# Two-layer hybrid of gated convolution, state-space mixer, linear recurrence and feed-forward networks

A Trainium2 kernel in raw Bass, and a series of changes to it. Each change is traced through the code, then its result is given.

The kernel streams weight pieces through an eight-slot ring, and each piece is split into a high and a low part so that three matmuls stand for one fp32 product. The scalar engine makes the high parts, Pool or the vector engine makes the low parts, and the tensor engine accumulates in the PSUM banks `A[0]` to `A[3]` and `B`. Norms go round the engines: squares on the scalar engine, sums on the tensor engine, the mean on the vector engine, the power on Pool, and `spread_scale` back into `A[3]`. State-space groups 1 to 6 run in hardware loops, with groups 0 and 7 outside them. Every order between engines, and most orders inside the vector engine, comes from counting semaphores such as `pieces_done`, `operand_ready`, `sums_ready` and `dve_steps`.

## The inputs

The reference program's inputs, by name, type and shape:

~~~text
x: float32 [1, 256, 1024]
mix_pre_g: float32 [1, 1024]
w_in: float32 [1, 1024, 10272]
gate_b: float32 [1, 2048]
glu_b: float32 [1, 2048]
conv_dw_w: float32 [1, 31, 1024]
conv_dw_b: float32 [1, 1024]
conv_ln_g: float32 [1, 1024]
conv_ln_b: float32 [1, 1024]
conv_pw_w: float32 [1, 1024, 1024]
conv_pw_b: float32 [1, 1024]
ssm_conv_w: float32 [1, 4, 4096]
ssm_conv_b: float32 [1, 4096]
dt_bias: float32 [1, 32]
a_log: float32 [1, 32]
d_skip: float32 [1, 32]
ssm_norm_g: float32 [1, 2048]
ssm_out_w: float32 [1, 2048, 1024]
w_out: float32 [1, 1024, 1024]
mix_post_g: float32 [1, 1024]
ffn_pre_g: float32 [1, 1024]
w_gate_up: float32 [1, 1024, 5632]
w_down: float32 [1, 2816, 1024]
ffn_post_g: float32 [1, 1024]
norm1_g_2: float32 [1, 1024]
w_in_2: float32 [1, 1024, 3584]
lru_conv_w_2: float32 [1, 4, 1024]
lru_conv_b_2: float32 [1, 1024]
lru_wa_2: float32 [1, 16, 64, 64]
lru_ba_2: float32 [1, 1024]
lru_wx_2: float32 [1, 16, 64, 64]
lru_bx_2: float32 [1, 1024]
lru_lambda_2: float32 [1, 1024]
sc_conv_w_2: float32 [1, 3, 512]
w_out_2: float32 [1, 1536, 1024]
norm2_g_2: float32 [1, 1024]
w_up_2: float32 [1, 1024, 6144]
ffn_conv_w_2: float32 [1, 3, 6144]
w_down_2: float32 [1, 3072, 1024]
final_g_2: float32 [1024]
~~~

## The kernel

This version passes the check below. Parts that the changes do not touch are left out, as marked.

~~~python
from contextlib import ExitStack
import numpy as np
import concourse.bass as bass
from concourse import mybir
F32 = mybir.dt.float32
F32R = mybir.dt.float32r
ALU = mybir.AluOpType
ACT = mybir.ActivationFunctionType
P = 128
T = 256
D = 1024
KD = D // P
TT = T // P
PIECE = 8 * P
RING = 8
LEAD = 6
PAIRS = RING // 2
CONV_K = 31
PAD = CONV_K - 1
GROUPS = 8
HEADS = 32
HPG = HEADS // GROUPS
HD = 64
D_INNER = 2 * D
SSM_K = 4
FFN = 2816
KF = FFN // P
D_LRU = 1024
D_SC = 512
KSC = D_SC // P
LRU_K = 4
SC_K = 3
FFN2 = 3 * D
KF2 = FFN2 // P
FFN_K = 3
RMS_EPS = 1e-6
LN_EPS = 1e-5
RG_C = 8.0
# ... lines 39 to 44 left out
IN_AT, OUT_AT = (0, 1, 3, 4, 6, 7), (2, 5)
# ... lines 46 to 55 left out
PIECES = DOWN2 + KF2
# ... lines 57 to 59 left out
PARAMS = [("mix_pre_g", KD), ("glu_b", 2 * KD), ("conv_dw_w", KD * CONV_K), ("conv_dw_b", KD),
# ... lines 61 to 66 left out
AT = {}
NPAR = 0
# ... lines 69 to 71 left out
STAGED_MIX = KD
STAGED_FFN1 = STAGED_MIX + 2 * KD
STAGED_SC = STAGED_FFN1 + KF + KD
STAGED_LRU = STAGED_SC + KSC
class Count:
    def __init__(self, sem):
        self.sem, self.n, self.turn = sem, 0, None
    def value(self):
        return self.n if self.turn is None else self.n + self.per * self.turn
    def up(self, instruction):
        instruction.then_inc(self.sem, 1)
        self.n += 1
        return self.value()
    def enter(self, turn, per):
        self.turn, self.per, self.start = turn, per, self.n
    def leave(self, turns):
        assert self.n - self.start == self.per, (self.n - self.start, self.per)
        self.n, self.turn = self.start + self.per * turns, None
def hybrid_kernel(nc, x_in, weights, params_in, w_dt, lru_w, consts, out):
    cs_dram = nc.dram_tensor("cs_dram", [HEADS + HPG, T], F32).ap()
    stack = ExitStack()
    with stack:
        def sb(name, shape, dt=F32, scope=stack):
            return scope.enter_context(nc.sbuf_tensor(name, shape, dt))
        def sem(name):
            return stack.enter_context(nc.semaphore(name))
        raw = sb("raw", [P, RING, PIECE])
        w_hi = sb("w_hi", [P, RING, PIECE], F32R)
        w_lo = sb("w_lo", [P, RING, PIECE], F32R)
        x = sb("x", [P, KD, T])
        h_hi = sb("h_hi", [P, KD, T], F32R)
        h_lo = sb("h_lo", [P, KD, T], F32R)
        par = sb("par", [P, NPAR])
        cst = sb("cst", [P, 5 * P])
        half = sb("half", [P, TT])
        zero = sb("zero", [P, P], F32R)
        mean = sb("mean", [P, T])
        moment = sb("moment", [P, TT])
        scale = sb("scale", [P, TT])
        stage = sb("stage", [P, 2, T])
        stage2 = sb("stage2", [P, 2, T])
        ident = cst[:, 0:P]
        ones = cst[:, P:2 * P]
        mask = cst[:, 2 * P:5 * P]
        s1 = ExitStack()
        v = sb("v", [P, KD, PAD + T], scope=s1)
        acc = sb("acc", [P, KD, T], scope=s1)
        s1.close()
        s2 = ExitStack()
        conv_hi = sb("conv_hi", [P, KD, T], F32R, s2)
        conv_lo_pad = sb("conv_lo_pad", [P, KD * PAD], scope=s2)
        conv_lo = sb("conv_lo", [P, KD, T], F32R, s2)
# ... lines 124 to 162 left out
        s6.close()
        xp, rg = sq_wide, m_wide
        A = [stack.enter_context(nc.psum_tensor(f"A{i}", [P, 512], F32)) for i in range(4)]
        B = stack.enter_context(nc.psum_tensor("B", [P, 4, 512], F32))
        sums = A[3][:, 0:TT]
        rstd = A[3][:, T:2 * T]
        A_SUMS, B_SUMS = (A[0], A[1]), (B[:, 0, :], B[:, 1, :])
        def acc_out(m):
            return B[:, m // 2, (m % 2) * T:(m % 2 + 1) * T]
        loaded = [sem(f"loaded{i}") for i in range(PAIRS)]
        x_loaded, const_loaded = sem("x_loaded"), sem("const_loaded")
        hi_ready, lo_ready, pieces_done = sem("hi_ready"), sem("lo_ready"), sem("pieces_done")
        pad_ready = sem("pad_ready")
        squares_ready, sums_ready = sem("squares_ready"), sem("sums_ready")
        mean_ready, scale_ready, rstd_ready = sem("mean_ready"), sem("scale_ready"), sem("rstd_ready")
        staged, stage_hi, operand_ready = sem("staged"), sem("stage_hi"), sem("operand_ready")
        act_steps, dve_steps = sem("act_steps"), sem("dve_steps")
        dt_raw_ready, dt_raw_used, cs_ready, tok_psum, scale_read = (
            sem("dt_raw_ready"), sem("dt_raw_used"), sem("cs_ready"), sem("tok_psum"), sem("scale_read"))
        gates_ready = sem("gates_ready")
        dt_abs, dt_exp = sem("dt_abs"), sem("dt_exp")
        cs_stored, csrow_loaded = sem("cs_stored"), sem("csrow_loaded")
        gate_ready, pairs_drained, drained = sem("gate_ready"), sem("pairs_drained"), sem("drained")
        conv_ready, silu_ready = sem("conv_ready"), sem("silu_ready")
        cb_ready, cb_used, xt_ready, xdt_ready = sem("cb_ready"), sem("cb_used"), sem("xt_ready"), sem("xdt_ready")
        seg_ready, dec_ready, m_ready, y_ready, yz_ready = (
            sem("seg_ready"), sem("dec_ready"), sem("m_ready"), sem("y_ready"), sem("yz_ready"))
        ysq_ready, ynhi_ready, yn_ready = (
            sem("ysq_ready"), sem("ynhi_ready"), sem("yn_ready"))
# ... lines 192 to 199 left out
        def col(name, c, n=1):
            return par[:, AT[name] + c:AT[name] + c + n]
        def dcol(name, c):
            return par[:, bass.ds(c + AT[name], 1)]
# ... lines 204 to 228 left out
        def _(pool):
# ... lines 230 to 234 left out
            def rsqrt(n):
                pool.wait_ge(mean_ready, n)
                nc.gpsimd.tensor_tensor(scale[:, :], moment[:, :], half[:, :], ALU.pow).then_inc(scale_ready, 1)
            def split_lo(p, turn=0):
                s = p % RING
                pool.wait_ge(hi_ready, p + 1 + 8 * turn)
                nc.gpsimd.tensor_tensor(w_lo[:, s, :], raw[:, s, :], w_hi[:, s, :].bitcast(F32),
                                        ALU.subtract).then_inc(lo_ready, 1)
# ... lines 243 to 250 left out
            with pool.Fori(0, GROUPS - 2) as i:
                for n in range(8):
                    split_lo(LOOP0 + n + LEAD, i)
                    if n == 5:
                        rsqrt(i + 3)
            for p in range(GATES0, UP1):
                split_lo(p + LEAD)
                if p == GATES0 + 5:
                    rsqrt(GROUPS + 1)
                if p == GATES0 + 11:
                    rsqrt(10)
            for n in range(11, 15):
                rsqrt(n)
            pool.wait_ge(lo_ready, LRUX0 + LEAD)
            for p in range(LRUX0, OUT2):
                split_lo(p + LEAD)
            for n in range(15, 17):
                rsqrt(n)
        @block.tensor
        def _(pe):
            mm = nc.tensor.matmul
            def tile(slot, j, hi, lo, dst, first, last, free=False):
                wh = w_hi[:, slot, j * P:(j + 1) * P]
                wl = w_lo[:, slot, j * P:(j + 1) * P]
                mm(dst, wh, lo, start=first, stop=False, skip_group_check=free)
                mm(dst, wh, hi, start=False, stop=False, skip_group_check=free)
                return mm(dst, wl, hi, start=False, stop=last, skip_group_check=free)
            def chunk_piece(p, turn, dst, hi, lo, operand=None):
                pe.wait_ge(lo_ready, p + 1 + 8 * turn)
                for k in range(KD):
                    if operand is not None:
                        pe.wait_ge(operand_ready, operand + k + 1)
                    ins = tile(p % RING, k, hi[:, k, :], lo[:, k, :], dst, k == 0, k == KD - 1)
                ins.then_inc(pieces_done, 1)
            def clear_accumulators():
                for b in range(4):
                    mm(B[:, b, :], zero[:, :], zero[:, :].unsqueeze(1).to_broadcast([P, 4, P]), start=True,
                       stop=False, skip_group_check=True)
            def square_sums(src, n0, banks=None):
                order = [(t, c) for c in range(KD) for t in range(TT)] if banks else \
                    [(t, c) for t in range(TT) for c in range(KD)]
                for t, c in order:
                    if t == 0:
                        pe.wait_ge(squares_ready, n0 + c + 1)
                    dst = banks[t][:, 0:1] if banks else sums[:, t:t + 1]
                    ins = mm(dst, src[:, c, t * P:(t + 1) * P], ones[:, 0:1], start=c == 0, stop=c == KD - 1)
                ins.then_inc(sums_ready, 1)
            def spread_scale(n):
                pe.wait_ge(scale_ready, n)
                for t in range(TT):
                    ins = mm(rstd[:, t * P:(t + 1) * P], scale[:, t:t + 1].to_broadcast([P, P]), ident, start=True,
                             stop=True)
                ins.then_inc(rstd_ready, 1)
            pe.wait_ge(const_loaded, 48)
            square_sums(acc, 0, A_SUMS)
            spread_scale(1)
            for c in range(KD):
                for j in range(2):
                    if c >= 2:
                        pe.wait_ge(pairs_drained, c - 1)
                    chunk_piece(GLU0 + 2 * c + j, 0, A[2 * (c % 2) + j][:, 0:T], h_hi, h_lo, 0 if c + j == 0 else None)
                if c == 0:
                    for k in range(KD):
                        pe.wait_ge(operand_ready, k + 1)
                        ins = mm(B[0:HEADS, 0, 0:T], wdt[:, k, :], acc[:, k, :], start=k == 0, stop=k == KD - 1)
                    ins.then_inc(dt_raw_ready, 1)
            pe.wait_ge(dt_raw_used, 1)
# ... lines 318 to 325 left out
            ins.then_inc(tok_psum, 1)
            def ring_bank(o):
                return A[o % 3][:, 0:T]
            def single(p, o, turn=0, g=0):
                if o >= 3:
                    pe.wait_ge(drained, o - 2 + 6 * g)
                chunk_piece(p, turn, ring_bank(o), h_hi, h_lo)
            for o in range(6):
                single(SSM0 + o, o)
            def cb(g):
                pe.wait_ge(silu_ready, 4 * g + 2)
                pe.wait_ge(scale_read, g + 1)
                mm(A[3][:, 0:T], gb[:, 0, 0:P], gb[:, 1, :], start=True, stop=True)
                mm(A[3][:, T:T + P], gb[:, 0, P:T], gb[:, 1, P:T], start=True, stop=True).then_inc(cb_ready, 1)
            def x_transposes(g):
                pe.wait_ge(silu_ready, 4 * g + 4)
# ... lines 342 to 355 left out
            def y_sums(g):
                pe.wait_ge(ysq_ready, g + 1)
                for t in range(TT):
                    for c in range(2):
                        ins = mm(sums[:, t:t + 1], ysq[:, c, t * P:(t + 1) * P], ones[:, 0:1],
                                 start=c == 0, stop=c == 1)
                ins.then_inc(sums_ready, 1)
            def y_scale(g):
                spread_scale(g + 2)
            def out_piece(p, turn, g, c):
                pe.wait_ge(lo_ready, p + 1 + 8 * turn)
                pe.wait_ge(yn_ready, 2 * g + c + 1)
                for m in range(KD):
                    ins = tile(p % RING, m, yn_hi[:, c, :], yn_lo[:, c, :], acc_out(m), False, False, True)
                ins.then_inc(pieces_done, 1)
            chain = {1: cb, 2: x_transposes, 3: y_products, 4: y_sums, 5: y_scale}
            def group_turn(g, base, t):
                for s in range(6):
                    single(base + IN_AT[s], 6 + s, t, g)
                    if s in (1, 3):
                        out_piece(base + OUT_AT[s // 2], t, g - 1, s // 2)
                    if s in chain:
                        chain[s](g)
# ... lines 379 to 382 left out
            with pe.Fori(0, GROUPS - 2) as i:
                group_turn(i + 1, LOOP0, i)
            g = GROUPS - 1
            for s in range(2 * KD):
                single(GATES0 + s + (s >= 2) + (s >= 4), 6 * GROUPS + s)
                if s in (1, 3):
                    out_piece(GATES0 + OUT_AT[s // 2], 0, g - 1, s // 2)
                if s in chain:
                    chain[s](g)
                if s == 7:
                    pe.wait_ge(scale_read, GROUPS + 1)
                    pe.wait_ge(conv_sum_ready, 1)
                    for c in range(KD):
                        ins = mm(A[3][:, 0:T], ones, acc[:, c, :], start=c == 0, stop=c == KD - 1)
                    ins.then_inc(sums_ready, 1)
                if s == 10:
                    square_sums(v, KD)
                if s == 11:
                    spread_scale(10)
            out_piece(TAIL0, 0, g, 0)
            out_piece(TAIL0 + 1, 0, g, 1)
            for m in range(KD):
                if m < 3:
                    pe.wait_ge(drained, 6 * GROUPS + 2 * KD - 2 + m)
                else:
                    pe.wait_ge(mix_drained, m - 2)
                chunk_piece(PW0 + m, 0, ring_bank(64 + m), conv_hi, conv_lo, KD if m == 0 else None)
            for m in range(KD):
                if m < 3:
                    pe.wait_ge(mix_drained, KD - 2 + m)
                else:
                    pe.wait_ge(squares_ready, 2 * KD + m - 2)
                chunk_piece(MIX0 + m, 0, ring_bank(72 + m), h_hi, h_lo, 2 * KD if m == 0 else None)
            square_sums(sq_wide, 2 * KD, B_SUMS)
            spread_scale(11)
            square_sums(sq_wide, 3 * KD, B_SUMS)
            spread_scale(12)
            def up_pair(base, j, turn, read=None, n=None, first_operand=None):
                for half_ in range(2):
                    if n is not None:
                        pe.wait_ge(read, n)
                    chunk_piece(base + 2 * j + half_, turn, A[j % 2 * 2 + half_][:, 0:T], h_hi, h_lo,
                                first_operand if half_ == 0 else None)
            up_pair(UP1, 0, 0, first_operand=3 * KD)
            up_pair(UP1, 1, 0)
            for j in range(2, 4):
                up_pair(UP1, j, 0, staged, STAGED_FFN1 + j - 1)
            with pe.Fori(1, UP1_TURNS) as i:
                for j in range(4):
                    up_pair(UP1, j, i, staged, i * 4 + (STAGED_FFN1 + j - 1))
            for j in range(UP1_TURNS * 4, KF):
                up_pair(UP1, j, 0, staged, STAGED_FFN1 + j - 1)
# ... lines 435 to 448 left out
            for n in range(DOWN1_REST * KD):
                p = DOWN1 + 2 * KD + n // 8
                m, k = n // DOWN1_REST, n % DOWN1_REST
                if n % 8 == 0:
                    pe.wait_ge(lo_ready, p + 1)
                if m == 0:
                    pe.wait_ge(operand_ready, done1 + 2 * KD + k + 1)
                ins = tile(p % RING, n % 8, hid_hi[:, 2 * KD + k, :], hid_lo[:, 2 * KD + k, :], acc_out(m),
                           False, False, True)
                if n % 8 == 7:
                    ins.then_inc(pieces_done, 1)
            square_sums(sq_wide, 4 * KD, A_SUMS)
            spread_scale(13)
            square_sums(sq_wide, 5 * KD, A_SUMS)
            spread_scale(14)
            ops = done1 + KF
            def block_gates(c):
                pe.wait_ge(xp_ready, c + 1)
                if c == 0:
                    pe.wait_ge(lru_w_loaded, 16)
                if c >= 2:
                    pe.wait_ge(bd_drained, c - 1)
                mm(B[:, 2 * (c % 2), 0:T], bd[:, c, 0, :], xp[:, c, 0:T], start=True, stop=True)
                mm(B[:, 2 * (c % 2) + 1, 0:T], bd[:, c, 1, :], xp[:, c, 0:T], start=True,
                   stop=True).then_inc(bd_ready, 1)
            for c in range(KD):
                if c >= 3:
# ... lines 476 to 531 left out
        def _(act):
            F = nc.scalar.activation
            own = Count(act_steps)
            def split_hi(p, turn=0):
                if p >= PIECES:
                    return
                s = p % RING
                if p % 2 == 0:
                    act.wait_ge(loaded[s // 2], 16 * (p // RING + 1) + 16 * turn)
                if p >= RING:
                    act.wait_ge(pieces_done, p + 1 - RING + 8 * turn)
                F(w_hi[:, s, :], raw[:, s, :], ACT.Copy).then_inc(hi_ready, 1)
            def split_stage(n, dst, turn=0, per=0):
                act.wait_ge(staged, n + 1 + per * turn)
                F(dst, stage[:, n % 2, :], ACT.Copy).then_inc(stage_hi, 1)
            act.wait_ge(x_loaded, 16)
            for c in range(KD):
                F(acc[:, c, :], x[:, c, :], ACT.Square).then_inc(squares_ready, 1)
            for p in range(2):
                split_hi(p)
            for k in range(KD):
                act.wait_ge(staged, k + 1)
                F(h_hi[:, k, :], acc[:, k, :], ACT.Copy).then_inc(stage_hi, 1)
            for p in range(2, LEAD):
                split_hi(p)
# ... lines 557 to 578 left out
            def load_csrow(g):
                at = slice(g * HPG, (g + 1) * HPG) if isinstance(g, int) else bass.ds(g * HPG, HPG)
                src = cs_dram[at, :]
                act.dma_start(csrow[:, :, :], src.partition_broadcast(P)).then_inc(csrow_loaded, 16)
            def drain_input(s, g, p, turn):
                act.wait_ge(pieces_done, p + 1 + 8 * turn)
# ... lines 585 to 588 left out
            def ring(o):
                return A[o % 3][:, 0:T]
# ... lines 591 to 595 left out
            def silu_bc(g):
                for j in (0, 1):
                    act.wait_ge(conv_ready, 4 * g + (j + 1))
                    F(gb[:, j, :], gb[:, j, :], ACT.Silu).then_inc(silu_ready, 1)
# ... lines 600 to 612 left out
            def decays(g):
                F(dec[:, :, :], dec[:, :, :], ACT.Exp, scale=-1.0).then_inc(dec_ready, 1)
            def y_squares(g):
                act.wait_ge(yz_ready, g + 1)
                F(ysq[:, :, :], y[:, :, :], ACT.Square).then_inc(ysq_ready, 1)
            def yn_high(g):
                act.wait_ge(scale_read, g + 2)
                F(yn_hi[:, :, :], y[:, :, :], ACT.Copy).then_inc(ynhi_ready, 1)
            act.wait_ge(scale_read, 1)
            exponents(0)
            def group_turn(g, base, t, at, count):
                left = list(range(count))
                def split():
                    if left:
                        split_hi(base + left.pop(0) + LEAD, t)
                silu_bc(g)
                split()
                drain_input(0, g, base + at[0], t)
                silu_x(g)
                split()
                drain_input(1, g, base + at[1], t)
                decays(g)
                split()
                if count == 8:
                    split()
                drain_input(2, g, base + at[2], t)
                split()
                drain_input(3, g, base + at[3], t)
                split()
                if count == 8:
                    split()
                y_squares(g)
                drain_input(4, g, base + at[4], t)
                exponents(g + 1)
                split()
                yn_high(g)
                drain_input(5, g, base + at[5], t)
                while left:
                    split()
# ... lines 652 to 658 left out
            silu_bc(g)
            def conv_operand(c):
                act.wait_ge(conv_norm, c + 1)
                if c >= 2:
                    act.wait_ge(operand_ready, KD + c - 1)
                n = own.up(F(stage[:, c % 2, :], acc[:, c, :], ACT.Silu, bias=col("conv_ln_b", c)))
                act.wait_ge(act_steps, n)
                F(conv_hi[:, c, :], stage[:, c % 2, :], ACT.Copy).then_inc(stage_hi, 1)
            for s in range(2 * KD):
                p = GATES0 + s + (s >= 2) + (s >= 4)
# ... lines 669 to 672 left out
                    silu_x(g)
                if s == 1:
                    decays(g)
                if s in (1, 3):
                    split_hi(p + 1 + LEAD)
                if s == 3:
                    y_squares(g)
                if s == 6:
                    yn_high(g)
                if s == 9:
                    for c in range(KD):
                        act.wait_ge(centred, c + 1)
                        F(v[:, c, 0:T], acc[:, c, :], ACT.Square).then_inc(squares_ready, 1)
                if s >= 12:
                    conv_operand(2 * s - 24)
                    conv_operand(2 * s - 23)
            split_hi(TAIL0 + LEAD)
            split_hi(TAIL0 + 1 + LEAD)
            act.wait_ge(drained, 6 * GROUPS + 2 * KD)
            for h in range(2):
                F(gates[:, h * KD:(h + 1) * KD, :], gates[:, h * KD:(h + 1) * KD, :], ACT.Sigmoid).then_inc(gates_ready, 1)
            staged_n = KD
            for m in range(KD):
                split_hi(PW0 + m + LEAD)
                split_stage(staged_n + m, h_hi[:, m, :])
            staged_n += KD
            def copy_and_square(src, dst_copy, dst_square):
                if dst_copy is not None:
                    F(dst_copy, src, ACT.Copy).then_inc(act_steps, 1)
                    own.n += 1
                F(dst_square, src, ACT.Square).then_inc(squares_ready, 1)
            for m in range(KD):
                split_hi(MIX0 + m + LEAD)
                act.wait_ge(pieces_done, MIX0 + m + 1)
                copy_and_square(A[(72 + m) % 3][:, 0:T], m_wide[:, m, :], sq_wide[:, m, 0:T])
            def residual_squares(n):
                for c in range(KD):
                    act.wait_ge(x_new, n + c + 1)
                    F(sq_wide[:, c, 0:T], x[:, c, :], ACT.Square).then_inc(squares_ready, 1)
            residual_squares(0)
            for k in range(KD):
# ... lines 714 to 799 left out
            def gelu2(n, b):
                act.wait_ge(conv2_ready, n + 1)
                F(tap[0][:, b, :], tap[0][:, b, :], ACT.Gelu_apprx_tanh).then_inc(gelu_ready, 1)
            def ffn2_pair(j, i, first=False):
                p = UP2 + 2 * j
                b = j % 2
# ... lines 806 to 831 left out
        def _(dve):
            V = nc.vector
            own = Count(dve_steps)
            def after(value):
                dve.wait_ge(dve_steps, value)
            def split_lo(p, turn=0):
                if p >= PIECES:
                    return
                s = p % RING
                dve.wait_ge(hi_ready, p + 1 + 8 * turn)
                V.tensor_tensor(w_lo[:, s, :], raw[:, s, :], w_hi[:, s, :].bitcast(F32), ALU.subtract).then_inc(lo_ready, 1)
            def operand_low(n, src, hi, lo):
                dve.wait_ge(stage_hi, n + 1)
                V.tensor_tensor(lo, src, hi.bitcast(F32), ALU.subtract).then_inc(operand_ready, 1)
            def mean_of(n, count, eps, banks=None):
                dve.wait_ge(sums_ready, n)
                if banks:
                    V.tensor_scalar(moment[:, 0:1], banks[0][:, 0:1], 1.0 / count, eps, ALU.mult, ALU.add)
                    return V.tensor_scalar(moment[:, 1:2], banks[1][:, 0:1], 1.0 / count, eps, ALU.mult, ALU.add)
                return V.tensor_scalar(moment[:, :], sums, 1.0 / count, eps, ALU.mult, ALU.add)
            def taps(c, ks, bias=None, fresh=True):
                dyn = not isinstance(c, int)
                def vs(k):
                    if dyn:
                        return v[:, bass.ds(c, 1), k:k + T].rearrange("p a t -> p (a t)")
                    return v[:, c, k:k + T]
                def w(k):
                    return dcol("conv_dw_w", c * CONV_K + k) if dyn else col("conv_dw_w", c * CONV_K + k)
                parts = (part[:, 0], part[:, 1])
                last = [None, None] if fresh else [own.value()] * 2
                for n, k in enumerate(ks):
                    dst = parts[n % 2]
                    if n < 2 and fresh:
                        b = bias if n == 0 else None
                        ins = V.tensor_scalar(dst, vs(k), w(k), b, ALU.mult,
                                              ALU.add if b is not None else ALU.bypass)
                    else:
                        after(last[n % 2])
                        ins = V.scalar_tensor_tensor(dst, vs(k), w(k), dst, ALU.mult, ALU.add)
                    last[n % 2] = own.up(ins)
                after(last[(len(ks) - 1) % 2])
                return own.value()
            def more_taps(c, ks):
                taps(c, ks, fresh=False)
            def add_parts(c, first=False):
                dyn = not isinstance(c, int)
                a = acc[:, bass.ds(c, 1), :].rearrange("p a t -> p (a t)") if dyn else acc[:, c, :]
                if first:
                    own.up(V.tensor_tensor(a, part[:, 0], part[:, 1], ALU.add))
                    return
                n = own.up(V.tensor_tensor(part[:, 0], part[:, 0], part[:, 1], ALU.add))
                after(n)
                n = own.up(V.tensor_tensor(a, a, part[:, 0], ALU.add))
                after(n)
            dve.wait_ge(x_loaded, 16)
            dve.wait_ge(const_loaded, 48)
            split_lo(0)
            split_lo(1)
            mean_of(1, D, RMS_EPS, A_SUMS).then_inc(mean_ready, 1)
            dve.wait_ge(rstd_ready, 1)
            for k in range(KD):
                V.scalar_tensor_tensor(acc[:, k, :], x[:, k, :], col("mix_pre_g", k), rstd, ALU.mult,
                                       ALU.mult).then_inc(staged, 1)
            for k in range(KD):
                operand_low(k, acc[:, k, :], h_hi[:, k, :], h_lo[:, k, :])
            for p in range(2, LEAD):
                split_lo(p)
            def log1p_first(e, t1, t2, t3, t4):
                after(own.up(V.tensor_scalar(t1, e, 2.0, None, ALU.add)))
                after(own.up(V.reciprocal(t2, t1)))
                after(own.up(V.tensor_tensor(t3, e, t2, ALU.mult)))
                own.up(V.tensor_scalar(t1, t3, 2.0, None, ALU.mult))
                after(own.up(V.tensor_tensor(t4, t3, t3, ALU.mult)))
                after(own.up(V.tensor_scalar(t2, t4, 1.0 / 15, None, ALU.mult)))
            def log1p_powers(t2, t4, ds):
                for d in ds:
                    after(own.up(V.scalar_tensor_tensor(t2, t2, 1.0 / d, t4, ALU.add, ALU.mult)))
            def log1p_last(t1, t2, dst):
                after(own.up(V.scalar_tensor_tensor(dst, t2, 1.0, t1, ALU.add, ALU.mult)))
# ... lines 911 to 935 left out
            GLU_TAPS, LOOP_TAPS = tuple(range(9)), tuple(range(9, CONV_K))
            dve.wait_ge(pad_ready, 4)
            for c in range(KD):
# ... lines 939 to 941 left out
                V.scalar_tensor_tensor(v[:, c, PAD:], A[2 * (c % 2) + 1][:, 0:T], col("glu_b", c), stage2[:, c % 2, :],
                                       ALU.add, ALU.mult).then_inc(pairs_drained, 1)
                dve.wait_ge(pairs_drained, c + 1)
                taps(c, GLU_TAPS, col("conv_dw_b", c))
# ... lines 946 to 952 left out
            def conv_inputs(g, js, drained_n):
                dyn = not isinstance(g, int)
                def w(j, k):
                    at = (g * 4 + j) * SSM_K + k
                    return dcol("ssm_conv_w", at) if dyn else col("ssm_conv_w", at)
                last = {}
                for k in range(SSM_K):
                    for j in js:
                        src = ubuf[:, j, k:k + T]
                        if k == 0:
                            dve.wait_ge(drained, drained_n + j + 1)
                            b = dcol("ssm_conv_b", g * 4 + j) if dyn else col("ssm_conv_b", g * 4 + j)
                            ins = V.tensor_scalar(gb[:, j, :], src, w(j, k), b, ALU.mult, ALU.add)
                        else:
                            after(last[j])
                            ins = V.scalar_tensor_tensor(gb[:, j, :], src, w(j, k), gb[:, j, :], ALU.mult, ALU.add)
                        if k < SSM_K - 1:
                            last[j] = own.up(ins)
                        else:
                            ins.then_inc(conv_ready, 1)
            def heads(k, g):
                t = tok[:, k, bass.ds(g * HPG, HPG)] if not isinstance(g, int) else tok[:, k, g * HPG:(g + 1) * HPG]
                return t.unsqueeze(2)
            def masked_scores(g):
                dve.wait_ge(cb_ready, g + 1)
                V.tensor_tensor(cbm[:, :], A[3][:, 0:3 * P], mask, ALU.mult).then_inc(cb_used, 1)
            def x_by_dt(g):
                dve.wait_ge(xt_ready, g + 1)
                for t in range(TT):
                    ins = V.tensor_tensor(xdt[:, t, :, :], A[3][:, t * T:(t + 1) * T].rearrange("p (a b) -> p a b", a=HPG),
                                          heads(t, g).to_broadcast([P, HPG, HD]), ALU.mult)
                    ins.then_inc(xdt_ready, 1)
            def decayed_scores(g):
                dve.wait_ge(dec_ready, g + 1)
                dve.wait_ge(cb_used, g + 1)
                V.tensor_tensor(dec[:, :, :], dec[:, :, :], cbm[:, :].unsqueeze(1).to_broadcast([P, HPG, 3 * P]),
                                ALU.mult).then_inc(m_ready, 1)
            def y_gated(g):
                dyn = not isinstance(g, int)
                dve.wait_ge(y_ready, g + 1)
                for c in range(2):
                    d = dcol("d_skip", g * 2 + c) if dyn else col("d_skip", g * 2 + c)
                    own.up(V.scalar_tensor_tensor(y[:, c, :], gb[:, 2 + c, :], d, A[3][:, c * T:(c + 1) * T],
                                                  ALU.mult, ALU.add))
                after(own.value())
                dve.wait_ge(drained, g * 6 + 6)
                V.tensor_tensor(y[:, :, :], y[:, :, :], zs[:, :, :], ALU.mult).then_inc(yz_ready, 1)
            def y_mean(g):
                mean_of(g + 2, 2 * P, RMS_EPS).then_inc(mean_ready, 1)
            def y_normed(g):
                dyn = not isinstance(g, int)
                dve.wait_ge(rstd_ready, g + 2)
                for c in range(2):
                    w = dcol("ssm_norm_g", g * 2 + c) if dyn else col("ssm_norm_g", g * 2 + c)
                    ins = V.scalar_tensor_tensor(y[:, c, :], y[:, c, :], w, rstd, ALU.mult, ALU.mult)
                    if c == 0:
                        own.up(ins)
                ins.then_inc(scale_read, 1)
            def y_low(g):
                dve.wait_ge(ynhi_ready, g + 1)
                for c in range(2):
                    V.tensor_tensor(yn_lo[:, c, :], y[:, c, :], yn_hi[:, c, :].bitcast(F32),
                                    ALU.subtract).then_inc(yn_ready, 1)
            def group_turn(g, first=False):
                conv_inputs(g, (0, 1), g * 6)
                if not first:
                    y_low(g - 1)
                conv_inputs(g, (2, 3), g * 6)
                masked_scores(g)
                taps(g, LOOP_TAPS[:6])
                x_by_dt(g)
                decayed_scores(g)
                more_taps(g, LOOP_TAPS[6:14])
                y_gated(g)
                more_taps(g, LOOP_TAPS[14:18])
                y_mean(g)
                more_taps(g, LOOP_TAPS[18:])
                add_parts(g)
                y_normed(g)
            group_turn(0, True)
            with dve.Fori(0, GROUPS - 2) as i:
                own.enter(i, 4 * (SSM_K - 1) + len(LOOP_TAPS) + 2 + 2 + 1)
                group_turn(i + 1)
                own.leave(GROUPS - 2)
            g = GROUPS - 1
            group_turn(g)
            y_low(g)
            V.memset(part[:, 0], 0.0).then_inc(conv_sum_ready, 1)
            dve.wait_ge(sums_ready, 10)
            after(own.up(V.tensor_scalar(mean[:, :], A[3][:, 0:T], 1.0 / D, None, ALU.mult)))
            for c in range(KD):
                V.tensor_tensor(acc[:, c, :], acc[:, c, :], mean[:, :], ALU.subtract).then_inc(centred, 1)
            mean_of(11, D, LN_EPS).then_inc(mean_ready, 1)
            dve.wait_ge(rstd_ready, 10)
            for c in range(KD):
                V.scalar_tensor_tensor(acc[:, c, :], acc[:, c, :], col("conv_ln_g", c), rstd, ALU.mult,
                                       ALU.mult).then_inc(conv_norm, 1)
            for c in range(KD):
                operand_low(KD + c, stage[:, c % 2, :], conv_hi[:, c, :], conv_lo[:, c, :])
            dve.wait_ge(pieces_done, PW0)
            dve.wait_ge(gates_ready, 2)
            staged_n = KD
            hi_n = 2 * KD
            for m in range(KD):
                dve.wait_ge(pieces_done, PW0 + m + 1)
                n = own.up(V.tensor_tensor(stage2[:, 0, :], acc_out(m), gates[:, KD + m, :], ALU.mult))
                V.scalar_tensor_tensor(stage2[:, 1, :], A[(64 + m) % 3][:, 0:T], col("conv_pw_b", m), gates[:, m, :],
                                       ALU.add, ALU.mult).then_inc(mix_drained, 1)
                after(n)
                dve.wait_ge(mix_drained, m + 1)
                V.tensor_tensor(stage[:, m % 2, :], stage2[:, 0, :], stage2[:, 1, :], ALU.add).then_inc(staged, 1)
                operand_low(hi_n + m, stage[:, m % 2, :], h_hi[:, m, :], h_lo[:, m, :])
            staged_n += KD
            hi_n += KD
            def residual_norm(sums_n, norm_n, gain):
                mean_of(sums_n, D, RMS_EPS, B_SUMS if sums_n < 14 else A_SUMS).then_inc(mean_ready, 1)
                dve.wait_ge(rstd_ready, norm_n)
                last = []
                for c in range(KD + 1):
                    if c < KD:
                        last.append(own.up(V.scalar_tensor_tensor(m_wide[:, c, :], m_wide[:, c, :], col(gain, c),
                                                                  rstd, ALU.mult, ALU.mult)))
                    if c:
                        after(last[c - 1])
                        V.tensor_tensor(x[:, c - 1, :], x[:, c - 1, :], m_wide[:, c - 1, :],
                                        ALU.add).then_inc(x_new, 1)
            def normed_operand(sums_n, norm_n, gain, hi_n):
                mean_of(sums_n, D, RMS_EPS, B_SUMS if sums_n < 14 else A_SUMS).then_inc(mean_ready, 1)
                dve.wait_ge(rstd_ready, norm_n)
                def low(k):
                    operand_low(hi_n + k, stage[:, k % 2, :], h_hi[:, k, :], h_lo[:, k, :])
                for k in range(KD):
                    if k >= 2:
                        dve.wait_ge(operand_ready, hi_n + k - 1)
                    V.scalar_tensor_tensor(stage[:, k % 2, :], x[:, k, :], col(gain, k), rstd, ALU.mult,
                                           ALU.mult).then_inc(staged, 1)
                    if k >= 1:
                        low(k - 1)
                low(KD - 1)
            dve.wait_ge(squares_ready, 3 * KD)
            residual_norm(12, 11, "mix_post_g")
            normed_operand(13, 12, "ffn_pre_g", hi_n)
            hi_n += KD
            staged_n += KD
            dve.wait_ge(lo_ready, UP1 + LEAD)
            def ffn_pair(p, turn, pair, hi, lo):
                b = (p // 2) % 2
                split_lo(p + LEAD, turn)
                dve.wait_ge(pieces_done, p + 2 + 8 * turn)
# ... lines 1102 to 1108 left out
                    at = bass.ds(i * 4 + j, 1)
                    ffn_pair(UP1 + 2 * j, i, i * 4 + j, hid_hi[:, at, :].rearrange("p a t -> p (a t)"),
                             hid_lo[:, at, :].rearrange("p a t -> p (a t)"))
            for j in range(4 * UP1_TURNS, KF):
                ffn_pair(UP1 + 2 * j, 0, j, hid_hi[:, j, :], hid_lo[:, j, :])
            hi_n += KF
            staged_n += KF
            for p in range(DOWN1, LRUX0):
                split_lo(p + LEAD)
            dve.wait_ge(squares_ready, 5 * KD)
            residual_norm(14, 13, "ffn_post_g")
            dve.wait_ge(sp_exp, 1)
            log1p_first(sp[:, 1, :], sp[:, 2, :], sp[:, 3, :], sp[:, 4, :], sp[:, 5, :])
            log1p_powers(sp[:, 3, :], sp[:, 5, :], (13, 11, 9, 7, 5, 3))
            log1p_last(sp[:, 2, :], sp[:, 3, :], sp[:, 6, :])
            n = own.up(V.tensor_scalar(sp[:, 2, :], col("lru_lambda_2", 0, KD), -1.0, 0.0, ALU.mult, ALU.max))
            after(n)
            n = own.up(V.tensor_tensor(sp[:, 3, :], sp[:, 2, :], sp[:, 6, :], ALU.add))
            after(n)
            V.tensor_scalar(sp[:, 7, :], sp[:, 3, :], -RG_C, None, ALU.mult).then_inc(c_ready, 1)
            n = own.up(V.memset(u2[:, :, 0:LRU_K - 1], 0.0))
            after(n)
# ... lines 1131 to 1198 left out
            def add_accumulated(p_last):
                for m in range(KD):
                    dve.wait_ge(pieces_done, p_last + (m | 1) + 1)
                    V.tensor_tensor(x[:, m, :], x[:, m, :], acc_out(m), ALU.add).then_inc(x_new, 1)
            add_accumulated(OUT2 + KSC)
            normed_operand(16, 15, "norm2_g_2", hi_n)
# ... lines 1205 to 1211 left out
            def hid2_low(n, b):
                dve.wait_ge(stage_hi, n + (hi_n + 1))
                at = slice(n, n + 1) if isinstance(n, int) else bass.ds(n, 1)
                V.tensor_tensor(hid_lo[:, at, :].rearrange("p a t -> p (a t)"), stage[:, b, :],
                                hid_hi[:, at, :].rearrange("p a t -> p (a t)").bitcast(F32),
                                ALU.subtract).then_inc(operand_ready, 1)
            def ffn2_pair(j, i, first=False):
                p = UP2 + 2 * j
                b = j % 2
# ... lines 1221 to 1256 left out
            add_accumulated(DOWN2 + 2 * KD)
            mean_of(17, D, RMS_EPS, A_SUMS).then_inc(mean_ready, 1)
            dve.wait_ge(rstd_ready, 16)
            dve.wait_ge(x_new, 4 * KD)
# ... lines 1261 to 1263 left out
def _pieces(w):
    m = w.shape[1] // P
    return [w[:, c * P:(c + 1) * P].reshape(8, P, P).transpose(1, 0, 2).reshape(P, PIECE) for c in range(m)]
def _tiles(w, ks, by_row=False):
    order = [(k, m) for k in ks for m in range(8)] if by_row else [(k, m) for m in range(8) for k in ks]
    cut = [w[k * P:(k + 1) * P, m * P:(m + 1) * P] for k, m in order]
    return [np.concatenate(cut[i:i + 8], axis=1) for i in range(0, len(cut), 8)]
# ... lines 1271 to 1273 left out
    def chunk(w, at):
        return _pieces(w[:, at:at + P])
# ... lines 1276 to 1317 left out
def pack_params(a):
    def cols(v):
        return v.reshape(-1, P).T
    def taps(w):
        return w.reshape(w.shape[0], -1, P).transpose(2, 1, 0).reshape(P, -1)
    def grouped(w):
# ... lines 1324 to 1327 left out
    def head_column(v):
        return np.concatenate([v, np.zeros(P - HEADS, v.dtype)]).reshape(P, 1)
# ... lines 1330 to 1337 left out
def kernel(**inputs):
# ... lines 1339 to 1359 left out
    args = [nc.dram_tensor(k, v.shape, mybir.dt.from_np(v.dtype), kind="ExternalInput").ap() for k, v in arrays.items()]
    args.append(nc.dram_tensor("out_0_dram", (P, KD, T), F32, kind="ExternalOutput").ap())
# ... lines 1362 to 1366 left out
~~~

## The check

Each version is built for the chip and then run in the instruction-level simulator with its race detector on. The run must end, and the outputs must be finite and agree with the reference within bounds. A version can fail by a data race (a PSUM bank conflict among them), a semaphore race, a deadlock, NaN or inf, wrong values, a read of memory that it has not written, or a refusal by the build. The simulator fills memory that was never written with NaN and refuses most reads of bytes that still belong to an earlier tile.

## Change 1, to the kernel above

~~~diff
--- before.py
+++ after.py
@@ -106,6 +106,7 @@
         half = sb("half", [P, TT])
         zero = sb("zero", [P, P], F32R)
         mean = sb("mean", [P, T])
+        sq_sum = sb("sq_sum", [P, 2, T])
         moment = sb("moment", [P, TT])
         scale = sb("scale", [P, TT])
         stage = sb("stage", [P, 2, T])
@@ -173,7 +174,7 @@
         x_loaded, const_loaded = sem("x_loaded"), sem("const_loaded")
         hi_ready, lo_ready, pieces_done = sem("hi_ready"), sem("lo_ready"), sem("pieces_done")
         pad_ready = sem("pad_ready")
-        squares_ready, sums_ready = sem("squares_ready"), sem("sums_ready")
+        squares_ready, sums_ready, squares_summed = sem("squares_ready"), sem("sums_ready"), sem("squares_summed")
         mean_ready, scale_ready, rstd_ready = sem("mean_ready"), sem("scale_ready"), sem("rstd_ready")
         staged, stage_hi, operand_ready = sem("staged"), sem("stage_hi"), sem("operand_ready")
         act_steps, dve_steps = sem("act_steps"), sem("dve_steps")
@@ -295,6 +296,11 @@
                     dst = banks[t][:, 0:1] if banks else sums[:, t:t + 1]
                     ins = mm(dst, src[:, c, t * P:(t + 1) * P], ones[:, 0:1], start=c == 0, stop=c == KD - 1)
                 ins.then_inc(sums_ready, 1)
+            def summed_squares(n):
+                pe.wait_ge(squares_summed, n)
+                for t in range(TT):
+                    ins = mm(sums[:, t:t + 1], sq_sum[:, 0, t * P:(t + 1) * P], ones[:, 0:1], start=True, stop=True)
+                ins.then_inc(sums_ready, 1)
             def spread_scale(n):
                 pe.wait_ge(scale_ready, n)
                 for t in range(TT):
@@ -302,7 +308,7 @@
                              stop=True)
                 ins.then_inc(rstd_ready, 1)
             pe.wait_ge(const_loaded, 48)
-            square_sums(acc, 0, A_SUMS)
+            summed_squares(1)
             spread_scale(1)
             for c in range(KD):
                 for j in range(2):
@@ -406,18 +412,18 @@
                     pe.wait_ge(drained, 6 * GROUPS + 2 * KD - 2 + m)
                 else:
                     pe.wait_ge(mix_drained, m - 2)
-                chunk_piece(PW0 + m, 0, ring_bank(64 + m), conv_hi, conv_lo, KD if m == 0 else None)
+                chunk_piece(PW0 + m, 0, ring_bank(64 + m), conv_hi, conv_lo, KD if m == 0 else 0)
             for m in range(KD):
                 if m < 3:
                     pe.wait_ge(mix_drained, KD - 2 + m)
                 else:
                     pe.wait_ge(squares_ready, 2 * KD + m - 2)
-                chunk_piece(MIX0 + m, 0, ring_bank(72 + m), h_hi, h_lo, 2 * KD if m == 0 else None)
+                chunk_piece(MIX0 + m, 0, ring_bank(72 + m), h_hi, h_lo, 2 * KD if m == 0 else 0)
             square_sums(sq_wide, 2 * KD, B_SUMS)
             spread_scale(11)
             square_sums(sq_wide, 3 * KD, B_SUMS)
             spread_scale(12)
-            def up_pair(base, j, turn, read=None, n=None, first_operand=None):
+            def up_pair(base, j, turn, read=None, n=None, first_operand=0):
                 for half_ in range(2):
                     if n is not None:
                         pe.wait_ge(read, n)
@@ -457,7 +463,7 @@
                            False, False, True)
                 if n % 8 == 7:
                     ins.then_inc(pieces_done, 1)
-            square_sums(sq_wide, 4 * KD, A_SUMS)
+            summed_squares(3)
             spread_scale(13)
             square_sums(sq_wide, 5 * KD, A_SUMS)
             spread_scale(14)
@@ -883,11 +889,23 @@
                 after(n)
                 n = own.up(V.tensor_tensor(a, a, part[:, 0], ALU.add))
                 after(n)
+            def sum_squares(src, n0):
+                last = [None, None]
+                for c in range(2, KD):
+                    b = c % 2
+                    dve.wait_ge(squares_ready, n0 + c + 1)
+                    if c >= 4:
+                        after(last[b])
+                    last[b] = own.up(V.tensor_tensor(sq_sum[:, b, :], src[:, c, 0:T],
+                                                     src[:, b, 0:T] if c < 4 else sq_sum[:, b, :], ALU.add))
+                after(last[1])
+                V.tensor_tensor(sq_sum[:, 0, :], sq_sum[:, 0, :], sq_sum[:, 1, :], ALU.add).then_inc(squares_summed, 1)
             dve.wait_ge(x_loaded, 16)
             dve.wait_ge(const_loaded, 48)
+            sum_squares(acc, 0)
+            mean_of(1, D, RMS_EPS).then_inc(mean_ready, 1)
             split_lo(0)
             split_lo(1)
-            mean_of(1, D, RMS_EPS, A_SUMS).then_inc(mean_ready, 1)
             dve.wait_ge(rstd_ready, 1)
             for k in range(KD):
                 V.scalar_tensor_tensor(acc[:, k, :], x[:, k, :], col("mix_pre_g", k), rstd, ALU.mult,
@@ -1065,7 +1083,7 @@
             staged_n += KD
             hi_n += KD
             def residual_norm(sums_n, norm_n, gain):
-                mean_of(sums_n, D, RMS_EPS, B_SUMS if sums_n < 14 else A_SUMS).then_inc(mean_ready, 1)
+                mean_of(sums_n, D, RMS_EPS).then_inc(mean_ready, 1)
                 dve.wait_ge(rstd_ready, norm_n)
                 last = []
                 for c in range(KD + 1):
@@ -1089,7 +1107,7 @@
                     if k >= 1:
                         low(k - 1)
                 low(KD - 1)
-            dve.wait_ge(squares_ready, 3 * KD)
+            sum_squares(sq_wide, 2 * KD)
             residual_norm(12, 11, "mix_post_g")
             normed_operand(13, 12, "ffn_pre_g", hi_n)
             hi_n += KD
@@ -1115,7 +1133,7 @@
             staged_n += KF
             for p in range(DOWN1, LRUX0):
                 split_lo(p + LEAD)
-            dve.wait_ge(squares_ready, 5 * KD)
+            sum_squares(sq_wide, 4 * KD)
             residual_norm(14, 13, "ffn_post_g")
             dve.wait_ge(sp_exp, 1)
             log1p_first(sp[:, 1, :], sp[:, 2, :], sp[:, 3, :], sp[:, 4, :], sp[:, 5, :])
~~~

It forms the squares' sums on the vector engine into `sq_sum` for the first norm and both `residual_norm` calls, swaps two of the matching `square_sums` for `summed_squares`, and gives later `chunk_piece` calls operand 0. Two things are to be checked: whether every `residual_norm` reads the PSUM columns its `sums_ready` count was raised for, and whether each `operand_ready` wait suffices for its matmuls.

`residual_norm` now calls `mean_of(sums_n, D, RMS_EPS)` without banks, so it reads `sums`, which is `A[3][:, 0:TT]`. `sums_ready` is raised to 1 by `summed_squares(1)`, to 9 by eight `y_sums`, to 10 by the channel mean, to 11 by `square_sums(v, KD)`, and to 12 by `square_sums(sq_wide, 2 * KD, B_SUMS)`. That last call still writes `B[:, 0, :]` and `B[:, 1, :]`.

`residual_norm(12, 11, "mix_post_g")` waits for 12 and then reads `A[3]`. The PW0 and MIX0 pieces use only `A[0]` to `A[2]`, and `spread_scale(10)` writes other columns. The Trainium skill's page on PSUM says a group's first matmul clears bits, not data. The two columns therefore still hold the sums of the convolution's centred squares from count 11. `residual_norm(14, 13, "ffn_post_g")` does read what `summed_squares(3)` wrote.

Operand 0 waits for at most 8, which the first GLU0 piece already passed. The leading PW0, MIX0 and UP1 pieces still wait up to 16, 24 and 32. These waits suffice, but the mixer's output is scaled by the wrong variance before it enters `x`.

Verdict: it gives wrong values.

Result: the version gave wrong values.

~~~text
output 0 (1, 256, 1024): relative error 3.583e-01 (under 2e-2 is asked for); farthest at (0, 1, 327): -28.025190353393555 for 10.971454620361328
~~~

## Change 2, to the kernel above

~~~diff
--- before.py
+++ after.py
@@ -389,15 +389,15 @@
                     out_piece(GATES0 + OUT_AT[s // 2], 0, g - 1, s // 2)
                 if s in chain:
                     chain[s](g)
-                if s == 7:
+                if s == 8:
                     pe.wait_ge(scale_read, GROUPS + 1)
                     pe.wait_ge(conv_sum_ready, 1)
                     for c in range(KD):
                         ins = mm(A[3][:, 0:T], ones, acc[:, c, :], start=c == 0, stop=c == KD - 1)
                     ins.then_inc(sums_ready, 1)
-                if s == 10:
+                if s == 12:
                     square_sums(v, KD)
-                if s == 11:
+                if s == 2 * KD - 2:
                     spread_scale(10)
             out_piece(TAIL0, 0, g, 0)
             out_piece(TAIL0 + 1, 0, g, 1)
@@ -406,7 +406,7 @@
                     pe.wait_ge(drained, 6 * GROUPS + 2 * KD - 2 + m)
                 else:
                     pe.wait_ge(mix_drained, m - 2)
-                chunk_piece(PW0 + m, 0, ring_bank(64 + m), conv_hi, conv_lo, KD if m == 0 else None)
+                chunk_piece(PW0 + m, 0, ring_bank(64 + m), conv_hi, conv_lo, KD if m == 0 else 0)
             for m in range(KD):
                 if m < 3:
                     pe.wait_ge(mix_drained, KD - 2 + m)
~~~

It moves the channel-mean matmuls, `square_sums(v, KD)` and `spread_scale(10)` to later gate steps, and gives later PW0 pieces operand 0. Two things are to be checked: whether the tensor engine can reach `spread_scale(10)` while `conv_operand` waits on `conv_norm`, and whether `lo_ready` covers the pieces preceding `square_sums(v, KD)` and `spread_scale(10)` while Pool waits in `rsqrt(10)`.

At gate step `s`, `single` gets `o` of 48 + s and waits for `drained` of 46 + s. At `s == 2 * KD - 2`, which is 14, it asks for 60: 48 group drains and the gates 0 to 11. The scalar engine's loop steps through the same sixteen gates and reaches `conv_operand(0)` at the end of step 12, with steps 0 to 11 behind it. The matmuls at `s == 8` raise `sums_ready` to 10, `centred` follows, and scalar step 9 raises `squares_ready` to 16. `square_sums(v, KD)` at `s == 12` then gives 11 and `mean_ready` 10. Nothing on this path waits for `conv_norm`, so `spread_scale(10)` is reached and releases it.

Pool calls `rsqrt(10)` at `p == GATES0 + 11`, after `split_lo(p + LEAD)` for piece GATES0 + 17, so `lo_ready` stands at GATES0 + 18. From `s` of 4 on, `single` takes piece GATES0 + s + 2. Steps 12 and 14 therefore need GATES0 + 15 and GATES0 + 17, and both are covered.

The later PW0 waits ask for 1 to 8, already passed at GLU0, while the first PW0 piece keeps 9 to 16.

Verdict: it passes the check.

Result: the version passed the check.

## Change 3, to the kernel above

~~~diff
--- before.py
+++ after.py
@@ -106,6 +106,7 @@
         half = sb("half", [P, TT])
         zero = sb("zero", [P, P], F32R)
         mean = sb("mean", [P, T])
+        sq_sum = sb("sq_sum", [P, 2, T])
         moment = sb("moment", [P, TT])
         scale = sb("scale", [P, TT])
         stage = sb("stage", [P, 2, T])
@@ -173,7 +174,7 @@
         x_loaded, const_loaded = sem("x_loaded"), sem("const_loaded")
         hi_ready, lo_ready, pieces_done = sem("hi_ready"), sem("lo_ready"), sem("pieces_done")
         pad_ready = sem("pad_ready")
-        squares_ready, sums_ready = sem("squares_ready"), sem("sums_ready")
+        squares_ready, sums_ready, squares_summed = sem("squares_ready"), sem("sums_ready"), sem("squares_summed")
         mean_ready, scale_ready, rstd_ready = sem("mean_ready"), sem("scale_ready"), sem("rstd_ready")
         staged, stage_hi, operand_ready = sem("staged"), sem("stage_hi"), sem("operand_ready")
         act_steps, dve_steps = sem("act_steps"), sem("dve_steps")
@@ -295,6 +296,11 @@
                     dst = banks[t][:, 0:1] if banks else sums[:, t:t + 1]
                     ins = mm(dst, src[:, c, t * P:(t + 1) * P], ones[:, 0:1], start=c == 0, stop=c == KD - 1)
                 ins.then_inc(sums_ready, 1)
+            def summed_squares(n):
+                pe.wait_ge(squares_summed, n)
+                for t in range(TT):
+                    ins = mm(sums[:, t:t + 1], sq_sum[:, 0, t * P:(t + 1) * P], ones[:, 0:1], start=True, stop=True)
+                ins.then_inc(sums_ready, 1)
             def spread_scale(n):
                 pe.wait_ge(scale_ready, n)
                 for t in range(TT):
@@ -302,7 +308,7 @@
                              stop=True)
                 ins.then_inc(rstd_ready, 1)
             pe.wait_ge(const_loaded, 48)
-            square_sums(acc, 0, A_SUMS)
+            summed_squares(1)
             spread_scale(1)
             for c in range(KD):
                 for j in range(2):
@@ -413,7 +419,7 @@
                 else:
                     pe.wait_ge(squares_ready, 2 * KD + m - 2)
                 chunk_piece(MIX0 + m, 0, ring_bank(72 + m), h_hi, h_lo, 2 * KD if m == 0 else None)
-            square_sums(sq_wide, 2 * KD, B_SUMS)
+            summed_squares(2)
             spread_scale(11)
             square_sums(sq_wide, 3 * KD, B_SUMS)
             spread_scale(12)
@@ -457,7 +463,7 @@
                            False, False, True)
                 if n % 8 == 7:
                     ins.then_inc(pieces_done, 1)
-            square_sums(sq_wide, 4 * KD, A_SUMS)
+            summed_squares(3)
             spread_scale(13)
             square_sums(sq_wide, 5 * KD, A_SUMS)
             spread_scale(14)
@@ -883,11 +889,23 @@
                 after(n)
                 n = own.up(V.tensor_tensor(a, a, part[:, 0], ALU.add))
                 after(n)
+            def sum_squares(src, n0):
+                last = [None, None]
+                for c in range(2, KD):
+                    b = c % 2
+                    dve.wait_ge(squares_ready, n0 + c + 1)
+                    if c >= 4:
+                        after(last[b])
+                    last[b] = own.up(V.tensor_tensor(sq_sum[:, b, :], src[:, c, 0:T],
+                                                     src[:, b, 0:T] if c < 4 else sq_sum[:, b, :], ALU.add))
+                after(last[1])
+                V.tensor_tensor(sq_sum[:, 0, :], sq_sum[:, 0, :], sq_sum[:, 1, :], ALU.add).then_inc(squares_summed, 1)
             dve.wait_ge(x_loaded, 16)
             dve.wait_ge(const_loaded, 48)
+            sum_squares(acc, 0)
+            mean_of(1, D, RMS_EPS).then_inc(mean_ready, 1)
             split_lo(0)
             split_lo(1)
-            mean_of(1, D, RMS_EPS, A_SUMS).then_inc(mean_ready, 1)
             dve.wait_ge(rstd_ready, 1)
             for k in range(KD):
                 V.scalar_tensor_tensor(acc[:, k, :], x[:, k, :], col("mix_pre_g", k), rstd, ALU.mult,
@@ -1065,7 +1083,7 @@
             staged_n += KD
             hi_n += KD
             def residual_norm(sums_n, norm_n, gain):
-                mean_of(sums_n, D, RMS_EPS, B_SUMS if sums_n < 14 else A_SUMS).then_inc(mean_ready, 1)
+                mean_of(sums_n, D, RMS_EPS).then_inc(mean_ready, 1)
                 dve.wait_ge(rstd_ready, norm_n)
                 last = []
                 for c in range(KD + 1):
@@ -1089,7 +1107,7 @@
                     if k >= 1:
                         low(k - 1)
                 low(KD - 1)
-            dve.wait_ge(squares_ready, 3 * KD)
+            sum_squares(sq_wide, 2 * KD)
             residual_norm(12, 11, "mix_post_g")
             normed_operand(13, 12, "ffn_pre_g", hi_n)
             hi_n += KD
@@ -1115,7 +1133,7 @@
             staged_n += KF
             for p in range(DOWN1, LRUX0):
                 split_lo(p + LEAD)
-            dve.wait_ge(squares_ready, 5 * KD)
+            sum_squares(sq_wide, 4 * KD)
             residual_norm(14, 13, "ffn_post_g")
             dve.wait_ge(sp_exp, 1)
             log1p_first(sp[:, 1, :], sp[:, 2, :], sp[:, 3, :], sp[:, 4, :], sp[:, 5, :])
~~~

It sums the squares on the vector engine into `sq_sum` for the first norm and both `residual_norm` calls, with `summed_squares` finishing each sum on the tensor engine. Two things are to be checked: whether `sums` in `A[3]` is free when each `summed_squares` writes it and holds that sum when `mean_of` reads it, and whether every `sq_sum` access is ordered by `dve_steps`, `squares_summed` or `sums_ready`.

Before `summed_squares(1)` no matmul has written `A[3]`. Before `summed_squares(2)`, PW0 and MIX0 use `A[0]` to `A[2]`, and the vector engine's `conv_norm` reads of `rstd` precede the `operand_ready` of 16 that the first PW0 piece awaits. `summed_squares(3)` waits for `squares_summed` of 3, raised after the vector engine's `ffn_pair` calls and the scalar engine's `squares_ready` of 40, so both engines' UP1 work is behind it. `mean_of` waits for `sums_ready` 1, 12 and 14, the counts these calls raise. `spread_scale` writes the bank only after `scale_ready`, which follows that read. The second column's `start=True` spares the first, because the Trainium skill's page on PSUM says it clears bits, not data.

In `sum_squares`, the steps `c` of 2 and 3 write the two halves of `sq_sum`, and from 4 on `after(last[b])` orders each accumulation. `after(last[1])` is the sixth and highest count, so the final add sees both halves. It raises `squares_summed`, which the matmuls await. A later call rewrites `sq_sum` only after `mean_of` waited for the `sums_ready` those matmuls raised.

Verdict: it passes the check.

Result: the version passed the check.
